# A change to a kernel

A Trainium2 kernel in Tile for eight cores. Each change is traced through the code before it is run; then its result is given, and at the end why.

## The inputs

From the reference program:

~~~python
D_MODEL = 1024
BATCH = 1
SEQ = 256
DEPTH = 2
GRID_W = 64
CTX_LEN = 256
D_FF = 2816
H_RET = 4
RET_DV = D_MODEL // H_RET
RET_DK = RET_DV // 2
RET_CHUNK = 128
H_DIFF = 8
DIFF_DV = D_MODEL // H_DIFF
DIFF_DH = DIFF_DV // 2
Q_BLOCK = 128
ROPE_BASE = 10000.0
RET_DECAY_EXP0 = 5.0
EPS = 1e-6
N_MOD = 9
SPLIT_SIZES = (H_RET * RET_DK, H_RET * RET_DK, H_RET * RET_DV, H_RET * RET_DV,
               H_DIFF * 2 * DIFF_DH, H_DIFF * 2 * DIFF_DH, H_DIFF * DIFF_DV, 2 * D_MODEL)
SPLIT_POINTS = tuple(int(v) for v in np.cumsum(SPLIT_SIZES)[:-1])
IN_WIDTH = int(sum(SPLIT_SIZES))
kernel_name = "hybrid_retention_diffattn_dit_block"
_drawn_inputs = setup_float32
def setup_float32(seed: int = 0) -> dict:
    key = jax.random.key(0)
    ks = jax.random.split(key, 15)
    f32 = jnp.float32
    nrm = lambda k, shape, s: s * jax.random.normal(k, shape, f32)
    decay0 = jnp.log(2.0 ** (RET_DECAY_EXP0 + jnp.arange(H_RET, dtype=f32)) - 1.0)
    return {
        "x": nrm(ks[0], (BATCH, SEQ, D_MODEL), 1.0),
        "c": nrm(ks[1], (BATCH, D_MODEL), 1.0),
        "ctx": nrm(ks[2], (BATCH, CTX_LEN, D_MODEL), 1.0),
        "c_ctx": nrm(ks[3], (D_MODEL,), 1.0),
        "w_ada": nrm(ks[4], (DEPTH, D_MODEL, N_MOD * D_MODEL), D_MODEL ** -0.5),
        "b_ada": nrm(ks[5], (DEPTH, N_MOD * D_MODEL), 0.02),
        "norm_w": 1.0 + nrm(ks[6], (DEPTH, 6, D_MODEL), 0.02),
        "ffn_w_in": nrm(ks[7], (DEPTH, 2, D_MODEL, 2 * D_FF), D_MODEL ** -0.5),
        "ffn_w_out": nrm(ks[8], (DEPTH, 2, D_FF, D_MODEL), D_FF ** -0.5),
        "w_in": nrm(ks[9], (DEPTH, D_MODEL, IN_WIDTH), D_MODEL ** -0.5),
        "w_out": nrm(ks[10], (DEPTH, D_MODEL, D_MODEL), D_MODEL ** -0.5),
        "ret_decay_logit": decay0[None, None, :] + nrm(ks[11], (DEPTH, 2, H_RET), 0.1),
        "ret_gn_w": 1.0 + nrm(ks[12], (DEPTH, H_RET * RET_DV), 0.02),
        "diff_lambda": nrm(ks[13], (DEPTH, 4, DIFF_DH), 0.1),
        "diff_subln_w": 1.0 + nrm(ks[14], (DEPTH, DIFF_DV), 0.02),
    }
def setup_float32(seed=0):
    import zlib
    import numpy as np
    out = dict(_drawn_inputs(seed))
    spreads = {}
    factors = {'ret_gn_w': 5.383, 'diff_lambda': 3.055, 'diff_subln_w': 4.861}
    for name, (base, spread) in spreads.items():
        noise = np.random.default_rng([zlib.crc32(name.encode()), seed]).standard_normal(out[name].shape)
        drawn = base * np.exp(spread * noise) if base else spread * noise
        out[name] = jnp.asarray(drawn.astype(out[name].dtype))
    for name, factor in factors.items():
        out[name] = (out[name] * factor).astype(out[name].dtype)
    return out
def setup_inputs():
    return {k: jnp.asarray(v).astype(jnp.bfloat16) for k, v in setup_float32(0).items()}
~~~

## The kernel

This version passes the check below. Parts that the changes do not touch are left out, as marked.

~~~python
import math
import numpy as np
import ml_dtypes
import concourse.bass as bass
from concourse import mybir
from concourse.kernels.custom_comms import mesh
BF = mybir.dt.bfloat16
F32 = mybir.dt.float32
I32 = mybir.dt.int32
ACT = mybir.ActivationFunctionType
OP = mybir.AluOpType
# ... lines 12 to 17 stand in the diff
DFF = 2816
FT = ((0, 128), (128, 128), (256, 96))
AX8 = ("core_a", "core_b", "hbm")
def input_shard_spec():
    return {
        "x": (None, AX8, None),
        "ctx": (None, AX8, None),
        "c": (None, AX8),
        "c_ctx": (AX8,),
        "w_ada": (None, AX8, None),
# ... lines 28 to 30 left out
NTAB = 512 + 1024
def _const_table():
    tab = np.zeros((128, NTAB), np.float64)
    t = np.arange(256)
    p = np.arange(128)
    ang = t[None, :] * (10000.0 ** (-(p % 64) / 64.0))[:, None]
    sgn = np.where(p < 64, 1.0, -1.0)[:, None]
    tab[:, 0:256] = np.cos(ang)
    tab[:, 256:512] = np.sin(ang) * sgn
    rc = (p // 32) % 2
    pos = np.where(rc[:, None] == 0, t[None, :] // 64, t[None, :] % 64)
    ang = pos * (10000.0 ** (-(p % 16) / 16.0))[:, None]
    tab[:, 512:768] = np.cos(ang) * 0.125
    tab[:, 768:1024] = np.cos(ang)
    tab[:, 1024:1280] = np.sin(ang) * 0.125
# ... lines 46 to 105 stand in the diff
            n = (9216 - lo) // 1024
            for i in range(n):
                a = lo + i * 1024
                load(t[:, a:a + 1024], ins["w_ada"][l][:, a:a + 1024])
            adas[l] = t
        def load_ffn_in(l, i):
            t = wp.tile([128, 8, 704], BF, tag=f"fi{(2 * l + i) % 3}", name=f"fi{l}{i}")
            src = ins["ffn_w_in"][l, i].rearrange("(k p) c -> p k c", p=128)
            for k in range(0, 8, 4):
                for h in range(2):
                    load(t[:, k:k + 4, h * 352:(h + 1) * 352],
                         src[:, k:k + 4, bass.ds(pid * 352 + h * DFF, 352)])
            wins[l, i] = t
        def load_ffn_out(l, i):
            t = wp.tile([128, 3, D], BF, tag=f"fo{(2 * l + i) % 3}", name=f"fo{l}{i}")
            src = ins["ffn_w_out"][l, i]
            load(t[:, 0:2, :], src[0:256, :].rearrange("(k p) c -> p k c", p=128))
            load(t[0:96, 2, :], src[256:352, :])
            wouts[l, i] = t
        hd = pid // 2
        odd = pid % 2
        def load_mix(l):
            t = wp.tile([128, 8, 1280], BF, tag="mw", name=f"mw{l}")
            src = ins["w_in"][l].rearrange("(k p) c -> p k c", p=128)
            offs = [hd * 128, hd * 128 + 512, pid * 128 + 3072, pid * 128 + 4096,
                    pid * 128 + 1024, None, pid * 128 + 5120, pid * 128 + 2048,
# ... lines 132 to 138 stand in the diff
            mixo[l] = o
        load_ffn_in(0, 0)
        load_ffn_out(0, 0)
        load_ada(0)
        dl = cp.tile([128, 2, 2], BF, name="dl")
        lamv = cp.tile([128, 2, 4, 64], BF, name="lamv")
        wg = cp.tile([128, 2, 2, 128], BF, name="wg")
        for l in range(2):
            load(dl[:, l, :], ins["ret_decay_logit"][l][:, bass.ds(hd, 1)]
                 .rearrange("a b -> b a").partition_broadcast(128))
            load(lamv[:, l, :, :], ins["diff_lambda"][l].unsqueeze(0).partition_broadcast(128))
            load(wg[:, l, 0, :], ins["ret_gn_w"][l:l + 1, bass.ds(pid * 128, 128)].partition_broadcast(128))
            load(wg[:, l, 1, :], ins["diff_subln_w"][l:l + 1, :].partition_broadcast(128))
        load(tab[:], tabd[:, :])
        load_mix(0)
# ... lines 154 to 173 stand in the diff
        S.activation(th0[:], ct_sb[:], ACT.Tanh, scale=0.5)
        sc = cp.tile([128, 2], F32, name="sc")
        V.scalar_tensor_tensor(sc[:], th0[:], 1.0, ct_sb[:], op0=OP.add, op1=OP.mult)
# ... lines 177 to 205 stand in the diff
            m = mod[l]
            V.scalar_tensor_tensor(tmp[:], m[:, (3 * b + 1) * 8:(3 * b + 2) * 8, :], 1.0,
# ... lines 208 to 220 stand in the diff
                Gt = ap.tile([128, 8, 32], BF, tag=f"coG{s}", name="co")
                S.copy(Gt[:], tmp[:, :, s].unsqueeze(2).broadcast_to([128, 8, 32]))
                coef["G", l, b, s] = Gt
# ... lines 224 to 235 stand in the diff
            for it in range(2):
                a = sp.tile(shape, F32, tag="nw_a" + tag, name="nw_a")
# ... lines 238 to 284 stand in the diff
                        PE.matmul(ps[:, c2, :], lhsT=wt(i, c), rhs=rhs(i),
                                  start=(i == 0), stop=(i == len(kt) - 1))
# ... lines 287 to 317 stand in the diff
                              start=(k == 0), stop=(k == 7))
            return ps
        def mix(l, s, hT, full):
            isx = s == 0
            w = mixw[l]
# ... lines 323 to 332 stand in the diff
                    S.copy(raw[:], ps[:])
                    t1 = mp.tile([128, 2, 256], BF, tag="t1", name="t1")
                    t2 = mp.tile([128, 2, 256], BF, tag="t2", name="t2")
                    if nm == "r":
                        V.tensor_mul(t1[:], raw[:], cosr.unsqueeze(1).broadcast_to([128, 2, 256]))
# ... lines 338 to 344 stand in the diff
                    V.tensor_add(o[:], t1[:], t2[:])
                elif nm == "d" and full:
                    S.mul(o[:, 0, :], ps[:, 0, :], 0.125)
                    S.copy(o[:, 1, :], ps[:, 1, :])
                else:
# ... lines 350 to 373 stand in the diff
            krT, kdT = qk["r"][:, n - 1, :], qk["d"][:, n - 1, :]
            kv[s] = (krT, kdT, vt)
            if not full:
                return None
            qrT, qdT = qk["r"][:, 0, :], qk["d"][:, 0, :]
            srcs = [kv[1] + (mcx[l],), kv[0] + (mxx[l],)] if isx else [kv[1] + (mxx[l],)]
# ... lines 380 to 449 stand in the diff
            V.tensor_copy(mT[:], pT[:])
# ... lines 451 to 453 left out
        def setup_mix():
            dlf = cp.tile([128, 4], F32, name="dlf")
            V.tensor_copy(dlf[:], dl[:].rearrange("p l d -> p (l d)"))
            dab = cp.tile([128, 4], F32, name="dab")
            V.tensor_scalar(dab[:], dlf[:], -1.0, None, op0=OP.mult)
            V.tensor_tensor(dab[:], dab[:], dlf[:], op=OP.max)
# ... lines 460 to 466 left out
            lsum = cp.tile([128, 4], F32, name="lsum")
            V.tensor_reduce(lsum[:], lprod[:].rearrange("p l a d -> p (l a) d"), axis=AX.X, op=OP.add)
            S.activation(lsum[:], lsum[:], ACT.Exp)
            nlam = cp.tile([128, 2], F32, name="nlam")
# ... lines 471 to 473 left out
            for l in range(2):
                V.tensor_scalar(nlam[:, l:l + 1], nlam[:, l:l + 1], -lam_init[l], None, op0=OP.add)
            wgs = cp.tile([128, 2, 2, 128], BF, name="wgs")
# ... lines 477 to 484 stand in the diff
            mxx, mcx, mk = {}, {}, {}
            for l in range(2):
                mxx[l] = cp.tile([128, 2, 256], BF, name=f"mxx{l}")
                mcx[l] = cp.tile([128, 2, 256], BF, name=f"mcx{l}")
            for i, (dst, sgn, off, cmp) in enumerate(((mxx, 1.0, 0.0, OP.is_ge), (mxx, -1.0, 0.0, OP.is_le),
                                                      (mcx, 1.0, 256.0, None), (mcx, -1.0, 256.0, None))):
                dd = qp.tile([128, 2, 256], F32, tag=f"src{i % 2}", name="dd")
                V.tensor_scalar(dd[:], dist[:], sgn, off, op0=OP.mult, op1=OP.max if cmp else OP.add)
                if cmp:
                    mk = mp.tile([128, 2, 256], BF, tag="raw", name="mk")
                    V.tensor_scalar(mk[:], dist[:], 0.0, None, op0=cmp)
                for l in range(2):
# ... lines 497 to 500 left out
                    if i % 2:
                        V.tensor_add(dst[l][:], dst[l][:], e[:])
            P_.update(lg=lg, nlam=nlam, wgs=wgs, mxx=mxx, mcx=mcx)
        ada(0, 0, 16, adaA)
        coef_ab(0, 0)
        hs = {s: pre(0, 0, s) for s in (1, 0)}
        for l in range(2):
            last = l == 1
            ys = {}
# ... lines 510 to 515 stand in the diff
            post(l, 0, 1, ys[1])
# ... lines 517 to 530 stand in the diff
# ... lines 531 to 533 left out
            if not last:
# ... lines 535 to 546 stand in the diff
            post(l, 2, 0, ys[0])
            if not last:
# ... lines 549 to 561 stand in the diff
~~~

## The check

Each version is built for the chip and then run in the instruction-level simulator with its race detector on. The run must end, and the outputs must be finite and agree with the reference within bounds. A version can fail by a data race, a semaphore race, a deadlock, NaN or inf, wrong values, a read of memory that it has not written, or a refusal by the build. The simulator fills memory that was never written with NaN and refuses most reads of bytes that still belong to an earlier tile. Tile gives a tile its slot at its first write; tiles of one tag take their slots in the order in which the code first writes them, while other ready work may be reordered; a deadlock over slots is found when the kernel is built.

## Change 1, to the kernel above

~~~diff
--- before.py
+++ after.py
@@ -12,6 +12,8 @@
 AX = mybir.AxisListType
 G8 = [list(range(8))]
 EPS = 1e-6
+RC2, RCA, RCB = 0.37551552, -3.3344152, 4.9974213
+MAGIC = float(0x5F3759DF)
 D = 1024
 NCT = 8
 T = 256
@@ -46,60 +48,229 @@
     tab[:, 1280:1536] = np.sin(ang)
     return tab.astype(ml_dtypes.bfloat16)
 def _ident_table():
-    tab = np.zeros((128, 384), np.float64)
+    tab = np.zeros((128, 576), np.float64)
     tab[:, 0:128] = np.eye(128)
-    tab[:, 128:256] = 1.0
+    tab[:, 128:256] = 1.0 / D
+    tab[:, 512:576] = 1.0
+    hi = float(np.float64(EPS).astype(ml_dtypes.bfloat16))
+    tab[0, 384:512], tab[1, 384:512] = hi, EPS - hi
     for m in range(128):
         first = (m // 16) % 2 == 0
         tab[m + 16 if first else m - 16, 256 + m] = -1.0 if first else 1.0
     return tab.astype(ml_dtypes.bfloat16)
+class _Eng:
+    def __init__(self, rec, real, name):
+        self._r, self._e, self._n = rec, real, name
+    def __getattr__(self, m):
+        f = getattr(self._e, m)
+        return lambda *a, **k: self._r.add(self._n, f, m, a, k)
+def _is_ap(x):
+    return hasattr(x, "tensor") and hasattr(x, "shape")
+def _n(x):
+    return int(np.prod(list(x.shape)[1:])) if len(x.shape) > 1 else 1
+def _psum(x):
+    return x.space == bass.MemoryType.PSUM
+def _region(a):
+    ps, pn = a.ap[0]
+    ps = max(ps, 1)
+    p0, off = divmod(a.offset, ps)
+    m = 1
+    for st, n in sorted(a.ap[1:]):
+        if st == 0 or n == 1:
+            continue
+        if m == (1 << st) - 1 or (st == 1 and m == 1):
+            m = (1 << (st * n)) - 1
+        else:
+            m = sum(m << (st * i) for i in range(n))
+    return p0, p0 + pn, m << off
+def _hit(a, b):
+    return a[0] < b[1] and b[0] < a[1] and (a[2] & b[2]) != 0
+class _Rec:
+    LAT = {"PE": 200, "DVE": 150, "ACT": 155, "POOL": 0, "SP": 0, "GP": 200}
+    def __init__(self):
+        self.ops, self.hist, self.slots, self.first, self.gone = [], {}, {}, {}, set()
+    def tile(self, pool, bufs, shape, dt, tag=None, name=None):
+        t = pool.tile(shape, dt, tag=tag or name, name=name)
+        key = (id(pool), tag or name)
+        seq = self.slots.setdefault(key, [])
+        nm = t[:].tensor.name
+        if len(seq) >= bufs:
+            self.first[nm] = seq[-bufs]
+        seq.append(nm)
+        return t
+    def add(self, eng, f, m, args, kw, reads=None, writes=None, dur=None, done=None, dma=0):
+        if reads is None:
+            out = kw.get("out", args[0] if args else None)
+            writes = [out] + ([kw["accum_out"]] if kw.get("accum_out") is not None else [])
+            rest = list(args[(0 if "out" in kw else 1):]) + [v for k, v in kw.items() if k not in ("out", "accum_out")]
+            reads = [a for a in rest if _is_ap(a)]
+        if dur is None:
+            dur = self.cost(eng, m, writes[0], reads, kw)
+        i = len(self.ops)
+        deps = set()
+        sp = eng == "SP"
+        regs = [(a.tensor.name, _region(a)) for a in reads], [(a.tensor.name, _region(a)) for a in writes]
+        for nm, r in regs[0]:
+            assert nm not in self.gone, nm
+            deps.update(j for j, w, q in self.hist.get(nm, ()) if w and _hit(r, q))
+        for nm, r in regs[1]:
+            h = self.hist.get(nm)
+            if nm in self.first:
+                self.gone.add(self.first[nm])
+            if nm in self.first:
+                deps.update(j for j, _, _ in self.hist.get(self.first[nm], ()))
+            deps.update(j for j, _, q in (h or ()) if _hit(r, q) or (eng == "PE" and self.ops[j]["e"] == "PE"))
+        for nm, r in regs[0]:
+            self.hist.setdefault(nm, []).append((i, False, r))
+        for nm, r in regs[1]:
+            self.hist.setdefault(nm, []).append((i, True, r))
+        self.ops.append(dict(e=eng, f=f, m=m, a=args, k=kw, d=dur, done=done if done is not None else dur, deps=deps, dma=dma,
+                             w=writes[0].tensor.name))
+        return i
+    @staticmethod
+    def cost(eng, m, out, reads, kw):
+        n = _n(out)
+        if eng == "PE":
+            n = _n(kw["rhs"]) if "rhs" in kw else int(reads[0].shape[0])
+            return max(n, 32) / 1.95
+        n = max([n] + [_n(r) for r in reads])
+        if eng == "ACT":
+            return 51 + n / 1.2 + (0 if _psum(reads[0]) else 43) + (60 if kw.get("accum_out") is not None else 0)
+        if eng == "DVE":
+            sb = not any(_psum(r) for r in reads if _n(r) > 1) and not _psum(out)
+            two = sb and all(mybir.dt.size(r.dtype) == 2 for r in reads + [out] if _n(r) > 1)
+            if m in ("tensor_mul", "tensor_add", "tensor_sub", "tensor_tensor"):
+                n = n / 2 if two else n
+            elif m in ("tensor_scalar", "tensor_copy"):
+                n = n / 4 if two else (n / 2 if sb else n)
+            elif m == "reciprocal":
+                n = 8 * n
+            return 69 + n / 0.96
+        return 300
+    def emit(self):
+        ops = self.ops
+        n = len(ops)
+        succ = [[] for _ in range(n)]
+        for i, o in enumerate(ops):
+            for j in o["deps"]:
+                succ[j].append(i)
+        bl = [0.0] * n
+        for i in range(n - 1, -1, -1):
+            o = ops[i]
+            t = o["done"] + self.LAT[o["e"]]
+            bl[i] = max([t] + [bl[j] + t for j in succ[i]])
+        left = [len(o["deps"]) for o in ops]
+        fin = [0.0] * n
+        free = dict.fromkeys(self.LAT, 0.0)
+        dma = 0.0
+        sp_next = [i for i, o in enumerate(ops) if o["e"] == "SP"]
+        spp = 0
+        ready = {i for i in range(n) if left[i] == 0}
+        order = []
+        while ready:
+            best, bk = None, None
+            cand = []
+            for i in ready:
+                o = ops[i]
+                if o["e"] == "SP" and i != sp_next[spp]:
+                    continue
+                est = free[o["e"]]
+                for j in o["deps"]:
+                    p = ops[j]
+                    same = p["e"] == o["e"]
+                    lat = 0 if same and o["e"] == "PE" else self.LAT[p["e"]]
+                    if p["done"] == p["d"] and same and o["e"] in ("POOL", "SP"):
+                        lat = 0
+                    est = max(est, fin[j] + lat)
+                cand.append((est, i))
+            m = min(c[0] for c in cand)
+            est, i = max((c for c in cand if c[0] <= m + 30), key=lambda c: bl[c[1]])
+            o = ops[i]
+            if o["dma"]:
+                st = max(est + (400 if o["e"] == "POOL" else 1300), dma)
+                dma = st + o["dma"]
+                fin[i] = max(est + o["done"], dma + 700)
+                free[o["e"]] = est + o["d"]
+            else:
+                fin[i] = est + o["done"]
+                free[o["e"]] = est + o["d"]
+            if o["e"] == "SP":
+                spp += 1
+            o["t"] = est
+            order.append(i)
+            ready.discard(i)
+            for j in succ[i]:
+                left[j] -= 1
+                if left[j] == 0:
+                    ready.add(j)
+        assert len(order) == n
+        order.sort(key=lambda i: ops[i]["t"])
+        for i in order:
+            o = ops[i]
+            o["f"](*o["a"], **o["k"])
+        return max(fin)
 def kernel(tc, ins, outs):
     nc = tc.nc
     pid = nc.sync.partition_id()
-    V, S, PE, SP = nc.vector, nc.scalar, nc.tensor, nc.sync
+    R = _Rec()
+    V, S, PE = _Eng(R, nc.vector, "DVE"), _Eng(R, nc.scalar, "ACT"), _Eng(R, nc.tensor, "PE")
+    GP = _Eng(R, nc.gpsimd, "POOL")
     import contextlib
     with contextlib.ExitStack() as es:
-        wp = es.enter_context(tc.tile_pool(name="wp", bufs=1))
-        cp = es.enter_context(tc.tile_pool(name="cp", bufs=1))
-        ap = es.enter_context(tc.tile_pool(name="ap", bufs=2))
-        qp = es.enter_context(tc.tile_pool(name="qp", bufs=1))
-        mp = es.enter_context(tc.tile_pool(name="mp", bufs=2))
-        sp = es.enter_context(tc.tile_pool(name="sp", bufs=3))
-        psA = es.enter_context(tc.tile_pool(name="psA", bufs=3, space=bass.MemoryType.PSUM))
-        psY = es.enter_context(tc.tile_pool(name="psY", bufs=2, space=bass.MemoryType.PSUM))
-        psB = es.enter_context(tc.tile_pool(name="psB", bufs=2, space=bass.MemoryType.PSUM))
-        psS = es.enter_context(tc.tile_pool(name="psS", bufs=1, space=bass.MemoryType.PSUM))
-        def psum(pool, shape, dt=F32, tag="p"):
-            return pool.tile(shape, dt, tag=tag, name=tag)
+        BUFS = {"wp": 1, "cp": 1, "ap": 2, "qp": 1, "mp": 1, "sp": 1}
+        pools = {n: es.enter_context(tc.tile_pool(name=n, bufs=b)) for n, b in BUFS.items()}
+        PB = {0: 3, 1: 3, "S": 1, "M": 1}
+        pps = {n: es.enter_context(tc.tile_pool(name=f"ps{n}", bufs=b, space=bass.MemoryType.PSUM))
+               for n, b in PB.items()}
+        class _Pool:
+            def __init__(self, n):
+                self.n = n
+            def tile(self, shape, dt, tag=None, name=None):
+                return R.tile(pools[self.n], BUFS[self.n], shape, dt, tag=tag, name=name)
+        wp, cp, ap, qp, mp, sp = (_Pool(n) for n in ("wp", "cp", "ap", "qp", "mp", "sp"))
+        def psum(p, shape, dt=F32):
+            return R.tile(pps[p], PB[p], shape, dt, tag="p", name="p")
+        def nbytes(x):
+            return int(np.prod(list(x.shape))) * mybir.dt.size(x.dtype)
         idd = nc.inline_tensor(_ident_table(), name="identtab")
         tabd = nc.inline_tensor(_const_table(), name="consttab")
-        idt = cp.tile([128, 384], BF, name="idt")
+        idt = cp.tile([128, 576], BF, name="idt")
         tab = cp.tile([128, NTAB], BF, name="tab")
         xin = cp.tile([32, 2, D], BF, name="xin")
         cin = cp.tile([2, 128], BF, name="cin")
         adaA = wp.tile([128, 2048], BF, name="adaA")
         rows = cp.tile([96, 3, 128], BF, name="rows")
-        S.dma_start(out=adaA[:, 0:1024], in_=ins["w_ada"][0][:, 0:1024])
-        S.dma_start(out=cin[0:1, :], in_=ins["c"][:, :])
-        S.dma_start(out=cin[1:2, :], in_=ins["c_ctx"][:].unsqueeze(0))
-        S.dma_start(out=idt[:], in_=idd[:, :])
-        S.dma_start(out=adaA[:, 1024:2048], in_=ins["w_ada"][0][:, 1024:2048])
-        S.dma_start(out=xin[:, 1, :], in_=ins["ctx"][0])
-        S.dma_start(out=xin[:, 0, :], in_=ins["x"][0])
-        S.dma_start(out=rows[:, 0, :], in_=ins["norm_w"].rearrange("l n (c p) -> (l n c) p", p=128))
+        def early(out, in_):
+            R.add("SP", lambda: nc.scalar.dma_start(out=out, in_=in_), "dma", (), {}, reads=[], writes=[out],
+                  dur=60, done=1900, dma=max(100, nbytes(out) / 330))
+        early(adaA[:, 0:1024], ins["w_ada"][0][:, 0:1024])
+        early(cin[0:1, :], ins["c"][:, :])
+        early(cin[1:2, :], ins["c_ctx"][:].unsqueeze(0))
+        early(idt[:], idd[:, :])
+        early(adaA[:, 1024:2048], ins["w_ada"][0][:, 1024:2048])
+        early(xin[:, 1, :], ins["ctx"][0])
+        early(xin[:, 0, :], ins["x"][0])
+        early(rows[:, 0, :], ins["norm_w"].rearrange("l n (c p) -> (l n c) p", p=128))
         for l in range(2):
-            S.dma_start(out=rows[0:72, 1 + l, :], in_=ins["b_ada"][l].rearrange("(j p) -> j p", p=128))
-        ident, ones, rotm = idt[:, 0:128], idt[:, 128:256], idt[:, 256:384]
+            early(rows[0:72, 1 + l, :], ins["b_ada"][l].rearrange("(j p) -> j p", p=128))
+        ident, onesd, rotm = idt[:, 0:128], idt[:, 128:256], idt[:, 256:384]
+        epsr, one2 = idt[0:2, 384:512], idt[0:2, 512:544]
         adas, wins, wouts, mixw, mixo = {}, {}, {}, {}, {}
-        chain = []
+        chain, loads = [], []
         depth = [4]
-        def load(out, in_):
-            d = SP.dma_start(out=out, in_=in_)
-            if len(chain) >= depth[0]:
-                tc.add_manual_dep(d.ins, chain[-depth[0]].ins.name,
-                                  mybir.DependencyInfo(mybir.DependencyClass.Sync, mybir.DependencyReason.DATA),
-                                  reason="pace")
-            chain.append(d)
+        def load(out, in_, eff=1.0):
+            d = depth[0]
+            def go():
+                i = nc.sync.dma_start(out=out, in_=in_)
+                if len(chain) >= d:
+                    tc.add_manual_dep(i.ins, chain[-d].ins.name,
+                                      mybir.DependencyInfo(mybir.DependencyClass.Sync, mybir.DependencyReason.DATA),
+                                      reason="pace")
+                chain.append(i)
+            k = R.add("SP", go, "dma", (), {}, reads=[], writes=[out], dur=60, done=1900, dma=max(100, eff * nbytes(out) / 330))
+            if len(loads) >= d:
+                R.ops[k]["deps"].add(loads[-d])
+            loads.append(k)
         def load_ada(l):
             t = wp.tile([128, 9216], BF, tag="ada", name=f"ada{l}")
             lo = 2048 if l == 0 else 0
@@ -132,7 +303,7 @@
                     pid * 128 + 6144, pid * 128 + 7168]
             offs[5] = hd * 256 + (1 - odd) * 128 + 1024
             for j in [0, 1, 2, 3, 4, 5, 6, 7, 8, 9]:
-                load(t[:, :, j * 128:(j + 1) * 128], src[:, :, bass.ds(offs[j], 128)])
+                load(t[:, :, j * 128:(j + 1) * 128], src[:, :, bass.ds(offs[j], 128)], 2.0)
             mixw[l] = t
             o = wp.tile([128, D], BF, name=f"mo{l}")
             load(o[:], ins["w_out"][l])
@@ -154,20 +325,14 @@
         depth[0] = 2
         load_ffn_in(0, 1)
         load_ffn_out(0, 1)
-        load_ada(1)
-        load_ffn_in(1, 0)
-        load_ffn_out(1, 0)
-        load_mix(1)
-        load_ffn_in(1, 1)
-        load_ffn_out(1, 1)
         cosr, sinr = tab[:, 0:256], tab[:, 256:512]
         cosd = tab[:, 512:1024].rearrange("p (n t) -> p n t", n=2)
         sind = tab[:, 1024:1536].rearrange("p (n t) -> p n t", n=2)
-        def tr(pool, in_, pp, ff):
-            t = psum(pool, [ff, pp], BF)
+        def tr(in_, pp, ff):
+            t = psum("M", [ff, pp], BF)
             PE.transpose(t[:], in_, ident[0:pp, 0:pp])
             return t
-        cT = tr(psB, cin[:], 2, 128)
+        cT = tr(cin[:], 2, 128)
         ct_sb = cp.tile([128, 2], F32, name="ct_sb")
         V.tensor_copy(ct_sb[:], cT[:])
         th0 = cp.tile([128, 2], F32, name="th0")
@@ -177,29 +342,35 @@
         scb = cp.tile([128, 2], BF, name="scb")
         V.tensor_scalar(scb[:], sc[:], 0.5, None, op0=OP.mult)
         nwT = cp.tile([128, 2, 6, 8], F32, name="nwT")
-        pt = tr(psB, rows[0:96, 0, :], 96, 128)
+        pt = tr(rows[0:96, 0, :], 96, 128)
         V.tensor_copy(nwT[:].rearrange("p l n c -> p (l n c)"), pt[:])
         baT = cp.tile([128, 2, 72], F32, name="baT")
         for l in range(2):
-            pt = tr(psB, rows[0:72, 1 + l, :], 72, 128)
+            pt = tr(rows[0:72, 1 + l, :], 72, 128)
             V.tensor_copy(baT[:, l, :], pt[:])
         mod = {}
         for l in range(2):
             mod[l] = cp.tile([128, 72, 2], F32, name=f"mod{l}")
         def ada(l, lo, hi, wt):
             n = hi - lo
-            ps = psum(psS, [128, n, 2], tag="s")
+            ps = psum("M", [128, n, 2])
             for j in range(n):
                 PE.matmul(ps[:, j, :], lhsT=wt[:, (lo + j) * 128:(lo + j + 1) * 128], rhs=scb[:],
                           start=True, stop=True)
             part = qp.tile([128, n, 2], F32, tag="adp", name="adp")
             S.copy(part[:], ps[:])
             allp = qp.tile([128, 8, n, 2], F32, tag="adall", name="adall")
-            mesh.tile_mesh_einops_device(tc, allp[:], part[:], repeat="R p j s -> S p R j s",
-                                         replica_groups=G8, stream="a")
+            gather(allp[:], part[:], "R p j s -> S p R j s", "a")
             V.tensor_reduce(mod[l][:, lo:hi, :], allp[:].rearrange("p r j s -> p j s r"), axis=AX.X, op=OP.add)
             V.tensor_tensor(mod[l][:, lo:hi, :], mod[l][:, lo:hi, :],
                             baT[:, l, lo:hi].unsqueeze(2).broadcast_to([128, n, 2]), op=OP.add)
+        def gather(dst, src, pat, stream):
+            R.add("POOL", lambda: mesh.tile_mesh_einops_device(tc, dst, src, repeat=pat, replica_groups=G8, stream=stream),
+                  "ag", (), {}, reads=[src], writes=[dst], dur=120, done=2400, dma=max(300, nbytes(dst) / 360))
+        def scatter(dst, src, stream):
+            R.add("POOL", lambda: mesh.tile_mesh_einops_device(tc, dst, src, reduce="R p S f -> S p f", op=OP.add,
+                                                               replica_groups=G8, stream=stream),
+                  "rs", (), {}, reads=[src], writes=[dst], dur=800, done=4500, dma=nbytes(src) / 180)
         coef = {}
         def coef_ab(l, b, streams=(0, 1)):
             tmp = sp.tile([128, 8, 2], F32, tag="ctmp", name="ctmp")
@@ -208,13 +379,13 @@
                                    nwT[:, l, 2 * b, :].unsqueeze(2).broadcast_to([128, 8, 2]), op0=OP.add, op1=OP.mult)
             for s in streams:
                 A = ap.tile([128, 8, 32], BF, tag=f"coA{s}", name="co")
-                S.copy(A[:], tmp[:, :, s].unsqueeze(2).broadcast_to([128, 8, 32]))
+                S.mul(A[:], tmp[:, :, s].unsqueeze(2).broadcast_to([128, 8, 32]), RC2)
                 B = ap.tile([128, 8, 32], BF, tag=f"coB{s}", name="co")
                 S.copy(B[:], m[:, 24 * b:24 * b + 8, s].unsqueeze(2).broadcast_to([128, 8, 32]))
                 coef["A", l, b, s], coef["B", l, b, s] = A, B
         def coef_g(l, b, streams=(0, 1)):
             tmp = sp.tile([128, 8, 2], F32, tag="ctmp", name="ctmp")
-            V.scalar_tensor_tensor(tmp[:], mod[l][:, (3 * b + 2) * 8:(3 * b + 3) * 8, :], (1.0 if b == 1 else 0.5),
+            V.scalar_tensor_tensor(tmp[:], mod[l][:, (3 * b + 2) * 8:(3 * b + 3) * 8, :], (RC2 if b == 1 else 0.5 * RC2),
                                    nwT[:, l, 2 * b + 1, :].unsqueeze(2).broadcast_to([128, 8, 2]),
                                    op0=OP.mult, op1=OP.mult)
             for s in streams:
@@ -224,12 +395,11 @@
         xres = {}
         for s in (1, 0):
             xt = cp.tile([128, 8, 32], F32, name=f"xr{s}")
-            pt = psum(psB, [128, 8, 32], BF)
+            pt = psum(s, [128, 8, 32], BF)
             for c in range(8):
                 PE.transpose(pt[:, c, :], xin[:, s, c * 128:(c + 1) * 128], ident[0:32, 0:32])
             V.tensor_copy(xt[:], pt[:])
             xres[s] = xt
-        MAGIC = float(0x5F3759DF)
         def newton(out, m, shape, tag):
             y = sp.tile(shape, F32, tag="nw_y" + tag, name="nw_y")
             V.tensor_scalar(y[:].bitcast(I32), m.bitcast(I32), -0.5, MAGIC, op0=OP.mult, op1=OP.add)
@@ -238,47 +408,53 @@
                 V.tensor_mul(a[:], y[:], y[:])
                 V.scalar_tensor_tensor(a[:], a[:], -0.5, m, op0=OP.mult, op1=OP.mult)
                 if it == 0:
-                    y2 = sp.tile(shape, F32, tag="nw_y" + tag, name="nw_y2")
+                    y2 = sp.tile(shape, F32, tag="nw_z" + tag, name="nw_y2")
                     V.scalar_tensor_tensor(y2[:], a[:], 1.5, y[:], op0=OP.add, op1=OP.mult)
                     y = y2
                 else:
                     V.scalar_tensor_tensor(out, a[:], 1.5, y[:], op0=OP.add, op1=OP.mult)
         def rstd_of(src, s):
-            sq = sp.tile([128, 8, 32], BF, tag="sq", name="sq")
+            sq = sp.tile([128, 8, 32], BF, tag=f"sq{s}", name="sq")
             S.activation(sq[:], src, ACT.Square)
-            st = psum(psS, [128, 32], tag="s")
+            v = psum("S", [128, 32])
+            PE.matmul(v[:], lhsT=epsr, rhs=one2, start=True, stop=False)
             for c in range(8):
-                PE.matmul(st[:], lhsT=ones, rhs=sq[:, c, :], start=(c == 0), stop=(c == 7))
-            m = sp.tile([128, 32], F32, tag="ms", name="ms")
-            V.tensor_scalar(m[:], st[:], 1.0 / D, EPS, op0=OP.mult, op1=OP.add)
-            r = sp.tile([128, 32], BF, tag="rs", name="rs")
-            newton(r[:], m[:], [128, 32], "t")
+                PE.matmul(v[:], lhsT=onesd, rhs=sq[:, c, :], start=False, stop=(c == 7))
+            y0 = sp.tile([128, 32], F32, tag=f"ny{s}", name="ny")
+            V.tensor_scalar(y0[:].bitcast(I32), v[:].bitcast(I32), -0.5, MAGIC, op0=OP.mult, op1=OP.add)
+            a = sp.tile([128, 32], F32, tag=f"na{s}", name="na")
+            V.tensor_mul(a[:], y0[:], y0[:])
+            w = sp.tile([128, 32], F32, tag=f"nw{s}", name="nw")
+            V.tensor_mul(w[:], a[:], v[:])
+            p = sp.tile([128, 32], F32, tag=f"np{s}", name="np")
+            V.scalar_tensor_tensor(p[:], w[:], RCA, w[:], op0=OP.add, op1=OP.mult)
+            r = sp.tile([128, 32], BF, tag=f"nr{s}", name="nr")
+            V.scalar_tensor_tensor(r[:], p[:], RCB, y0[:], op0=OP.add, op1=OP.mult)
             return r[:].unsqueeze(1).broadcast_to([128, 8, 32])
         def post(l, b, s, y):
-            z = sp.tile([128, 8, 32], BF, tag="z", name="z")
+            z = sp.tile([128, 8, 32], BF, tag=f"z{s}", name="z")
             V.tensor_mul(z[:], y, coef["G", l, b, s][:])
             r = rstd_of(y, s)
-            u = sp.tile([128, 8, 32], BF, tag="u", name="u")
+            u = sp.tile([128, 8, 32], BF, tag=f"u{s}", name="u")
             V.tensor_mul(u[:], z[:], r)
             xt = xres[s]
             V.tensor_add(xt[:], xt[:], u[:])
         def pre(l, b, s):
             xt = xres[s]
             r = rstd_of(xt[:], s)
-            xa = sp.tile([128, 8, 32], BF, tag="xa", name="xa")
+            xa = sp.tile([128, 8, 32], BF, tag=f"xa{s}", name="xa")
             V.tensor_mul(xa[:], xt[:], coef["A", l, b, s][:])
-            h1 = sp.tile([128, 8, 32], BF, tag="h1", name="h1")
+            h1 = sp.tile([128, 8, 32], BF, tag=f"h1{s}", name="h1")
             V.tensor_mul(h1[:], xa[:], r)
-            h = sp.tile([128, 8, 32], BF, tag="h", name="h")
+            h = sp.tile([128, 8, 32], BF, tag=f"h{s}", name="h")
             V.tensor_add(h[:], h1[:], coef["B", l, b, s][:])
             hT = qp.tile([128, 8, 8, 32], BF, tag=f"hT{s}", name="hT")
-            mesh.tile_mesh_einops_device(tc, hT[:], h[:], repeat="R p c t -> S p R c t",
-                                         replica_groups=G8, stream=f"s{s}")
+            gather(hT[:], h[:], "R p c t -> S p R c t", f"s{s}")
             return hT
         def out_proj(s, kt, wt, rhs, scale):
             src = qp.tile([128, 8, 8, 32], BF, tag=f"src{s}", name="src")
             for cc in range(4):
-                ps = psum(psY, [128, 2, 256], tag="y")
+                ps = psum(s, [128, 2, 256])
                 for c2 in range(2):
                     c = cc * 2 + c2
                     for i, (k, kn) in enumerate(kt):
@@ -287,31 +463,28 @@
                 S.mul(src[:, :, cc * 2:cc * 2 + 2, :].rearrange("p r c t -> p c r t"),
                       ps[:].rearrange("p c (r t) -> p c r t", t=32), scale)
             y = ap.tile([128, 8, 32], BF, tag=f"y{s}", name="y")
-            mesh.tile_mesh_einops_device(tc, y[:].rearrange("p c t -> p (c t)"),
-                                         src[:].rearrange("p r c t -> p r (c t)"),
-                                         reduce="R p S f -> S p f", op=OP.add,
-                                         replica_groups=G8, stream=f"s{s}")
+            scatter(y[:].rearrange("p c t -> p (c t)"), src[:].rearrange("p r c t -> p r (c t)"), f"s{s}")
             return y[:]
         def ffn(l, i, s, hT):
             w, wo = wins[l, i], wouts[l, i]
-            hid = ap.tile([128, 3, 256], BF, tag=f"hid{s}", name="hid")
+            hid = sp.tile([128, 3, 256], BF, tag=f"hid{s}", name="hid")
             for j, (f0, fn) in enumerate(FT):
-                ps = psum(psA, [128, 2, 256])
+                ps = psum(s, [128, 2, 256])
                 for half in range(2):
                     for k in range(8):
                         PE.matmul(ps[0:fn, half, :], lhsT=w[:, k, half * 352 + f0:half * 352 + f0 + fn],
                                   rhs=hT[:, :, k, :], start=(k == 0), stop=(k == 7))
-                th = sp.tile([128, 256], BF, tag="th", name="th")
+                th = sp.tile([128, 256], BF, tag=f"th{s}", name="th")
                 S.activation(th[0:fn, :], ps[0:fn, 0, :], ACT.Tanh, scale=0.5)
-                u = sp.tile([128, 256], BF, tag="hu", name="hu")
+                u = sp.tile([128, 256], BF, tag=f"hu{s}", name="hu")
                 V.scalar_tensor_tensor(u[0:fn, :], th[0:fn, :], 1.0, ps[0:fn, 0, :], op0=OP.add, op1=OP.mult)
                 V.tensor_mul(hid[0:fn, j, :], u[0:fn, :], ps[0:fn, 1, :])
             return out_proj(s, FT, lambda i2, c: wo[0:FT[i2][1], i2, c * 128:(c + 1) * 128],
                             lambda i2: hid[0:FT[i2][1], i2, :], 0.5)
         kv = {}
-        def proj_fm(l, hT, cols):
+        def proj_fm(l, s, hT, cols):
             w = mixw[l]
-            ps = psum(psA, [128, len(cols), 256])
+            ps = psum(s, [128, len(cols), 256])
             for n, c in enumerate(cols):
                 for k in range(8):
                     PE.matmul(ps[:, n, :], lhsT=w[:, k, c * 128:(c + 1) * 128], rhs=hT[:, :, k, :],
@@ -323,10 +496,10 @@
             nlam, wgs, mxx, mcx = (P_[q] for q in ("nlam", "wgs", "mxx", "mcx")) if full else (None, None, None, None)
             n = 2 if full else 1
             qk = {}
-            hC = qp.tile([128, 8, 256], BF, tag="hC", name="hC")
+            hC = qp.tile([128, 8, 256], BF, tag=f"hC{s}", name="hC")
             V.tensor_copy(hC[:].rearrange("p c (r t) -> p c r t", t=32), hT[:].rearrange("p r c t -> p c r t"))
             for nm, cols in (("r", (0, 1)), ("d", (2, 3))):
-                ps = proj_fm(l, hT, cols if full else cols[1:])
+                ps = proj_fm(l, s, hT, cols if full else cols[1:])
                 o = qp.tile([128, n, 256], BF, tag=f"qk{nm}{s}", name="qk")
                 if isx:
                     raw = mp.tile([128, 2, 256], BF, tag="raw", name="raw")
@@ -338,7 +511,7 @@
                         V.tensor_mul(t2[0:64], raw[64:128], sinr[64:128].unsqueeze(1).broadcast_to([64, 2, 256]))
                         V.tensor_mul(t2[64:128], raw[0:64], sinr[0:64].unsqueeze(1).broadcast_to([64, 2, 256]))
                     else:
-                        pr = psum(psB, [128, 2, 256])
+                        pr = psum(s, [128, 2, 256])
                         PE.matmul(pr[:], lhsT=rotm, rhs=raw[:], start=True, stop=True)
                         V.tensor_mul(t1[:], raw[:], cosd)
                         V.tensor_mul(t2[:], pr[:], sind)
@@ -350,24 +523,24 @@
                     S.copy(o[:], ps[:])
                 qk[nm] = o
             vt = qp.tile([128, 2, 384], BF, tag=f"v{s}", name="vt")
-            U = mp.tile([128, 2, 2, 128], BF, tag="U", name="U") if full else None
+            U = mp.tile([128, 2, 2, 128], BF, tag=f"U{s}", name="U") if full else None
             for t in range(2):
-                ps = psum(psA, [128, 384])
+                ps = psum(s, [128, 384])
                 for k in range(8):
                     PE.matmul(ps[:], lhsT=hC[:, k, t * 128:(t + 1) * 128], rhs=w[:, k, 512:896],
                               start=(k == 0), stop=(k == 7))
                 S.copy(vt[:, t, :], ps[:])
                 if not full:
                     continue
-                pg = psum(psA, [128, 384])
+                pg = psum(s, [128, 384])
                 for k in range(8):
                     PE.matmul(pg[:], lhsT=hC[:, k, t * 128:(t + 1) * 128], rhs=w[:, k, 896:1280],
                               start=(k == 0), stop=(k == 7))
-                th = mp.tile([128, 384], BF, tag="gth", name="gth")
+                th = mp.tile([128, 384], BF, tag=f"gth{s}", name="gth")
                 S.activation(th[:], pg[:], ACT.Tanh, scale=0.5)
-                u1 = mp.tile([128, 128], BF, tag="gu", name="gu")
+                u1 = mp.tile([128, 128], BF, tag=f"gu{s}", name="gu")
                 V.scalar_tensor_tensor(u1[:], th[:, 0:128], 1.0, pg[:, 0:128], op0=OP.add, op1=OP.mult)
-                u2 = mp.tile([128, 128], BF, tag="gu2", name="gu2")
+                u2 = mp.tile([128, 128], BF, tag=f"gu2{s}", name="gu2")
                 V.scalar_tensor_tensor(u2[:], th[:, 128:256], 1.0, u1[:], op0=OP.add, op1=OP.mult)
                 V.tensor_mul(U[:, t, 0, :], u2[:], wgs[:, l, 0, :])
                 V.scalar_tensor_tensor(U[:, t, 1, :], th[:, 256:384], 1.0, wgs[:, l, 1, :], op0=OP.add, op1=OP.mult)
@@ -380,70 +553,70 @@
             ns = len(srcs)
             ST = qp.tile([128, 2 * ns, 256], BF, tag=f"ST{s}", name="ST")
             for g, (kr, _, _, M) in enumerate(srcs):
-                ps = psum(psB, [128, 2, 256])
+                ps = psum(s, [128, 2, 256])
                 for st in range(2):
                     PE.matmul(ps[:, st, :], lhsT=kr[:, st * 128:(st + 1) * 128], rhs=qrT, start=True, stop=True)
                 V.tensor_mul(ST[:, 2 * g:2 * g + 2, :], ps[:], M[:])
-            py = psum(psB, [128, 2, 256])
+            py = psum(s, [128, 2, 256])
             for t in range(2):
                 for st in range(2 * ns):
                     PE.matmul(py[:, t, :], lhsT=ST[:, st, t * 128:(t + 1) * 128],
                               rhs=srcs[st // 2][2][:, st % 2, 0:256], start=(st == 0), stop=(st == 2 * ns - 1))
-            ms = sp.tile([128, 4], F32, tag="mms", name="mms")
-            mv = sp.tile([128, 2, 2], F32, tag="mv", name="mv")
-            ysb = mp.tile([128, 2, 128], F32, tag="ysb", name="ysb")
+            ms = sp.tile([128, 4], F32, tag=f"mms{s}", name="mms")
+            mv = sp.tile([128, 2, 2], F32, tag=f"mv{s}", name="mv")
+            ysb = mp.tile([128, 2, 128], F32, tag=f"ysb{s}", name="ysb")
             for t in range(2):
-                bs = sp.tile([128, 6], F32, tag="bs", name="bs")
+                bs = sp.tile([128, 6], F32, tag=f"bs{s}", name="bs")
                 V.bn_stats(bs[:], py[:, t, :])
                 V.bn_aggr(mv[:, t, :], bs[:])
             S.copy(ysb[:], py[:, :, 0:128])
             V.tensor_scalar(ms[:, 0:2], mv[:, :, 1], EPS, None, op0=OP.add)
-            po = psum(psB, [128, 2, 128], tag="p")
-            Z = sp.tile([128, 4], F32, tag="Z", name="Z")
-            P = {}
+            po = psum("M", [128, 2, 128])
+            P, Z = {}, {}
             for t in range(2):
+                Z[t] = sp.tile([128, 2], F32, tag=f"Z{t}{s}", name="Z")
                 for c in range(2):
-                    ps = psum(psA, [128, ns * 256])
+                    ps = psum(s, [128, ns * 256])
                     for g in range(ns):
                         PE.matmul(ps[:, g * 256:(g + 1) * 256], lhsT=qdT[64 * c:64 * c + 64, t * 128:(t + 1) * 128],
                                   rhs=srcs[g][1][64 * c:64 * c + 64, :],
                                   start=True, stop=True)
-                    nm = sp.tile([128, 1], F32, tag="nm", name="nm")
+                    nm = sp.tile([128, 1], F32, tag=f"nm{s}", name="nm")
                     V.reduce_max(nm[:], ps[:], axis=AX.X, negate=True)
-                    p = qp.tile([128, ns * 256], BF, tag=f"P{t}{c}", name="P")
-                    S.activation(p[:], ps[:], ACT.Exp, bias=nm[:], accum_out=Z[:, 2 * t + c:2 * t + c + 1])
+                    p = qp.tile([128, ns * 256], BF, tag=f"P{t}{c}{s}", name="P")
+                    S.activation(p[:], ps[:], ACT.Exp, bias=nm[:], accum_out=Z[t][:, c:c + 1])
                     P[t, c] = p
             for t in range(2):
-                rz = sp.tile([128, 2], F32, tag="rz", name="rz")
-                V.reciprocal(rz[:], Z[:, 2 * t:2 * t + 2])
+                rz = sp.tile([128, 2], F32, tag=f"rz{s}", name="rz")
+                V.reciprocal(rz[:], Z[t][:])
                 V.tensor_mul(rz[:, 1:2], rz[:, 1:2], nlam[:, l:l + 1])
-                Dg = mp.tile([128, 2, 128], BF, tag="Dg", name="Dg")
+                Dg = mp.tile([128, 2, 128], BF, tag=f"Dg{s}", name="Dg")
                 for c in range(2):
                     V.tensor_scalar(Dg[:, c, :], ident, rz[:, c:c + 1], None, op0=OP.mult)
-                pa = psum(psY, [128, 2 * ns, 128], tag="y")
+                pa = psum(s, [128, 2 * ns, 128])
                 for st in range(2 * ns):
                     for c in range(2):
                         PE.matmul(pa[:, st, :], lhsT=P[t, c][:, st * 128:(st + 1) * 128], rhs=Dg[:, c, :],
                                   start=(c == 0), stop=(c == 1))
-                at = mp.tile([128, 2 * ns, 128], BF, tag="at", name="at")
+                at = mp.tile([128, 2 * ns, 128], BF, tag=f"at{s}", name="at")
                 V.tensor_copy(at[:], pa[:])
                 for st in range(2 * ns):
                     PE.matmul(po[:, t, :], lhsT=at[:, st, :], rhs=srcs[st // 2][2][:, st % 2, 256:384],
                               start=(st == 0), stop=(st == 2 * ns - 1))
-            msd = sp.tile([128, 2], F32, tag="msd", name="msd")
+            msd = sp.tile([128, 2], F32, tag=f"msd{s}", name="msd")
             for t in range(2):
-                junk = mp.tile([128, 128], BF, tag="junk", name="junk")
+                junk = mp.tile([128, 128], BF, tag=f"junk{s}", name="junk")
                 S.activation(junk[:], po[:, t, :], ACT.Square, scale=128.0 ** -0.5, accum_out=msd[:, t:t + 1])
             V.tensor_scalar(ms[:, 2:4], msd[:], EPS, None, op0=OP.add)
-            rn = sp.tile([128, 4], F32, tag="rn", name="rn")
-            newton(rn[:], ms[:], [128, 4], "m")
+            rn = sp.tile([128, 4], F32, tag=f"rn{s}", name="rn")
+            newton(rn[:], ms[:], [128, 4], f"m{s}")
             mT = qp.tile([128, 256], BF, tag=f"mT{s}", name="mT")
-            pT = psum(psB, [128, 256], BF)
+            pT = psum(s, [128, 256], BF)
             for t in range(2):
-                yn = mp.tile([128, 128], BF, tag="yn", name="yn")
+                yn = mp.tile([128, 128], BF, tag=f"yn{s}", name="yn")
                 V.tensor_scalar(yn[:], ysb[:, t, :], mv[:, t, 0:1], rn[:, t:t + 1], op0=OP.subtract, op1=OP.mult)
                 V.tensor_mul(yn[:], yn[:], U[:, t, 0, :])
-                m2 = mp.tile([128, 128], BF, tag="m2", name="m2")
+                m2 = mp.tile([128, 128], BF, tag=f"m2{s}", name="m2")
                 V.scalar_tensor_tensor(m2[:], po[:, t, :], rn[:, 2 + t:3 + t], U[:, t, 1, :], op0=OP.mult, op1=OP.mult)
                 V.tensor_add(m2[:], m2[:], yn[:])
                 PE.transpose(pT[:, t * 128:(t + 1) * 128], m2[:], ident)
@@ -477,8 +650,8 @@
             for l in range(2):
                 V.tensor_scalar(wgs[:, l, 0, :], wg[:, l, 0, :], 0.25, None, op0=OP.mult)
                 V.tensor_scalar(wgs[:, l, 1, :], wg[:, l, 1, :], 0.5 * (1.0 - lam_init[l]), None, op0=OP.mult)
-            dist = qp.tile([128, 2, 256], F32, tag="hC", name="dist")
-            nc.gpsimd.iota(dist[:], pattern=[[-128, 2], [1, 256]], base=0, channel_multiplier=-1,
+            dist = qp.tile([128, 2, 256], F32, tag="hC0", name="dist")
+            GP.iota(dist[:], pattern=[[-128, 2], [1, 256]], base=0, channel_multiplier=-1,
                            allow_small_or_imprecise_dtypes=True)
             lnk = cp.tile([128, 1], F32, name="lnk")
             V.memset(lnk[:], -0.5 * math.log(128.0))
@@ -510,6 +683,9 @@
             ys[1] = ffn(l, 0, 1, hs[1])
             if l == 0:
                 ada(0, 16, 72, adas[0])
+                load_ada(1)
+                load_ffn_in(1, 0)
+                load_ffn_out(1, 0)
                 coef_g(0, 0)
                 coef_ab(0, 1)
             ys[0] = ffn(l, 0, 0, hs[0])
@@ -517,14 +693,20 @@
             hs[1] = pre(l, 1, 1)
             if l == 0:
                 setup_mix()
-                coef_g(0, 1)
-                coef_ab(0, 2)
-                coef_g(0, 2)
             post(l, 0, 0, ys[0])
             hs[0] = pre(l, 1, 0)
             ys[1] = mix(l, 1, hs[1], not last)
             ys[0] = mix(l, 0, hs[0], True)
+            if l == 1:
+                coef_g(1, 1, (0,))
+                coef_ab(1, 2, (0,))
+                coef_g(1, 2, (0,))
             if l == 0:
+                load_mix(1)
+                load_ffn_in(1, 1)
+                load_ffn_out(1, 1)
+                coef_g(0, 1)
+                coef_ab(0, 2)
                 ada(1, 0, 72, adas[1])
             if not last:
                 post(l, 1, 1, ys[1])
@@ -535,12 +717,10 @@
                 ys[1] = ffn(l, 1, 1, hs[1])
             ys[0] = ffn(l, 1, 0, hs[0])
             if l == 0:
+                coef_g(0, 2)
                 coef_ab(1, 0)
                 coef_g(1, 0)
                 coef_ab(1, 1)
-                coef_g(1, 1, (0,))
-                coef_ab(1, 2, (0,))
-                coef_g(1, 2, (0,))
             if not last:
                 post(l, 2, 1, ys[1])
                 hs[1] = pre(l + 1, 0, 1)
@@ -549,13 +729,16 @@
                 hs[0] = pre(l + 1, 0, 0)
         xb = cp.tile([128, 8, 32], BF, name="xb")
         V.tensor_copy(xb[:], xres[0][:])
-        pt = psum(psB, [32, 8, 128], BF)
+        pt = psum(0, [32, 8, 128], BF)
         for c in range(8):
             PE.transpose(pt[:, c, :], xb[:, c, :], ident)
-        xo = cp.tile([32, D], BF, name="xo")
+        xo = qp.tile([32, D], BF, tag="src0", name="xo")
         S.copy(xo[:], pt[:].rearrange("t c f -> t (c f)"))
         fin = wp.tile([32, 8, D], BF, tag="ada", name="fin")
-        mesh.tile_mesh_einops_device(tc, fin[:], xo[:], repeat="R p f -> S p R f", replica_groups=G8, stream="s0")
+        gather(fin[:], xo[:], "R p f -> S p R f", "s0")
+        with tc.manual_schedule():
+            est = R.emit()
+        print("model", est)
         ov = outs[0][0].rearrange("(r p) f -> p r f", p=32)
-        SP.dma_start(out=ov[:, 0:4, :], in_=fin[:, 0:4, :])
-        S.dma_start(out=ov[:, 4:8, :], in_=fin[:, 4:8, :])
+        nc.sync.dma_start(out=ov[:, 0:4, :], in_=fin[:, 0:4, :])
+        nc.scalar.dma_start(out=ov[:, 4:8, :], in_=fin[:, 4:8, :])
~~~

### Trace

1. Hunks in order.
 - Constants RC2, RCA, RCB and MAGIC are added.
 - The ident table grows to 576 columns.
 - `_Eng`/`_Rec` record every op and `emit` replays them in a modelled order.
 - Pools: `mp` 2→1, `sp` 3→1, PSUM regrouped as {0:3, 1:3, S:1, M:1}.
 - Early loads and `load` are deferred. Weight loads for layer 1 move into the loop.
 - `ada`, `pre` and `out_proj` use `gather`/`scatter`.
 - `coef_ab` and `coef_g` carry RC2, and several coef calls move.
 - `rstd_of` has a new polynomial and an eps matmul.
 - Tags gain `{s}`. `Z` becomes two tiles. `dist` takes tag `hC0`, `xo` takes tag `src0`.
 - `R.emit()` runs under `tc.manual_schedule()`.

2. Ident table. `tab[:, 128:256] = 1.0 / D` is 2^-10, exact in bf16. Row 0 of 384:512 holds hi and row 1 holds EPS - hi; columns 512:576 are 1. `epsr` is [2,128] and `one2` is [2,32], so the K=2 matmul gives hi + (EPS - hi) = 1e-6 on all 128 x 32 outputs. The rotation columns are 256..383, so nothing overlaps.

3. rstd. The eps matmul has `start=True, stop=False`; then c = 0..7 add sq/1024 with `start=False`, stop at 7. Per the Trainium skill on PSUM, the first sets the written bits over its columns and the rest accumulate: v = mean + eps. Is the polynomial scaled rightly? With w = y0²v = 1: 1 - 3.3344152 + 4.9974213 = 2.6630061; times 0.37551552 is 1.0000. RC2 sits once in A (`S.mul(..., RC2)`) and once in G (`RC2 if b == 1 else 0.5 * RC2`); B has none. `pre` uses A·r, `post` uses G·r, so each product carries RC2 exactly once. `w` reads one PSUM input, `v`, beside SBUF `a`; `y0` reads PSUM as a 4-byte type. Legal for VectorE. The mix norm keeps the two-iteration `newton`, with no RC2.

4. newton with `sp` at one slot. y holds `nw_y`, y2 now holds `nw_z`, so y2's write can read y. The it=1 `a` replaces the it=0 `a`, whose last reader is the y2 write. Holds.

5. Does the recorder keep true dependences? A read takes deps on overlapping writers; a write takes deps on every overlapping access. PE writes to one tile are also ordered whatever the region, so a later `start=True` cannot slip inside another group of that bank. A first write of a new tile depends on all history of `seq[-bufs]`. `_region` on [128,8,32]: steps sorted 1 then 32 give a 256-bit mask; step 0 is skipped; a permuted view sorts back to the same mask. A bitcast I32/F32 keeps element size. `accum_out` is counted as a write; `bias=nm[:]` falls into `rest` and is a read.

6. Emission order. `est` is at least `fin[j] + lat` for every dep, and `fin` exceeds `t`, so sorting by `t` keeps producers first. SP ops go strictly by `sp_next`, so `chain[-d]` at replay names the same load as `loads[-d]`, early loads being in neither list. The final two DMAs are issued after emit.

7. Slots under reorder. For PSUM pool 0 with 3 slots, tile 4 waits for tile 1's accesses, 5 for 2, 6 for 3. Even if 5 is written before 4, each of the three chains has one live tile, so at most three are live in emission order; with slots taken from a free pool one is free. Can a tile be read after its replacement is written? In mix, py is read by bn_stats and the ysb copy before the four score tiles. ps and pg are two at once. po sits in M from its matmuls to the m2 reads; no other M tile is requested in between, since ada(1) comes after both mixes. No violation.

8. PSUM totals: 3+3+1+1 = 8 banks. Largest tiles: [128,2,256] fp32 is 2048 bytes, [32,8,128] bf16 2048, ada n=72 576. Each fits a bank. PE writing one half of py while VectorE reads the other is a same-bank pair that Tile serialises within a tensor.

9. Moved loads. `load_ada(1)` follows `ada(0, 16, 72, adas[0])`, so its write depends on those matmuls. `load_ffn_in(1,0)` has tag fi2, unused before. `load_mix(1)` comes after both layer-0 mixes, the last readers of mw printed. `load_ffn_in(1,1)` has index 3%3 = 0, after ffn(0,0). `fin` reuses "ada" after ada(1). All are recorded before their readers.

10. Moved coefs, two slots per tag.
 - A: (0,2) evicts (0,0), read by pre(0,0). (1,0) evicts (0,1), read by pre(0,1). (1,1) evicts (0,2). (1,2) evicts (1,0).
 - Lines 531 to 533 are left out; post(l,1,0) and pre(l,2,·) must stand there, since ffn(l,1,·) needs fresh hs.
 - G: (0,1) is recorded after the mixes and before post(0,1,1). (0,2) precedes post(0,2,1) and evicts (0,0). (1,0) evicts (0,1), whose posts are past. (1,1) at l=1 evicts (0,2). (1,2) evicts (1,0), read by post(1,0,0).
 Every key is written before use.

11. Shared tags. `dist` in hC0 is read until i=3 of setup_mix, before mix(0) writes hC. dd on src0/src1 comes after the ffn scatters were recorded, and before the next src. xo on src0 follows the last scatter. mk shares "raw", read in the loop that follows it. Lines 497 to 500 are not visible, so the tag of `e` stays open; with one slot only a same-tag overlap there would hurt.

12. Space, bytes per partition. wp: 4096+18432+33792+18432+20480+4096 = 99328. cp about 22600. ap 8192. qp about 47200. mp: 3072+10752 = 13824. sp about 13250. Total near 204400 against about 208 KiB. About 8 KB free, with mesh staging and unseen tiles not counted.

13. `Z[t]`: each is [128,2], both columns written by accum_out at c = 0 and 1, then read by `V.reciprocal(rz[:], Z[t][:])`. Good. vt, U, P and mT carry `{s}` and have one writer per mix.

14. Collectives. On each stream gather, matmuls, scatter, post and pre form one data chain, so their order per stream is unchanged; stream "a" is ordered through tags adp and adall. All cores record the same program. What the mesh helper does inside is not printed.

15. Recorder naming: `gone` and `first` need distinct tensor names for tiles all called "p". If names repeated, the assert would stop the build; the printed code does not settle it, though the design relies on it.

16. Weighing. No ordering, slot or value fault was found in the printed lines. The riskiest new access is reuse of single-slot tiles under reordered emission; it is closed by `deps.update(j for j, _, _ in self.hist.get(self.first[nm], ()))`. The residue is a builder refusal or a slot deadlock from unseen behaviour. The forecast is a pass.

Verdict before the run: it passes the check (chance of passing: 77 in 100).

### Result

The version passed the check.

## Why change 1 passed

A near version deadlocked:

~~~text
concourse.bass_interp.DeadlockException: Deadlock detected!
Tile mw1_145 (needed by I-1639, InstDMACopy from kernel.py::261) is waiting for a slot of tag 'mw' of pool 'wp' (bufs=1); all of that tag's slots are held by mw0_138.
Tile co_290 (needed by I-1155, InstTensorCopy from kernel.py::207) is waiting for a slot of tag 'coG0' of pool 'ap' (bufs=2); all of that tag's slots are held by co_215, co_282.
If the tiles on a line above must be live at the same time, raise bufs= for their tag or give some of them another tag.
Core 0, ins I-1166, InstActivation from kernel.py::207 deadlocked waiting for instruction I-1155, InstTensorCopy from kernel.py::207 to start in instruction I-1166
[cut]
~~~

From that version to this one (the hunks that bear on the fault; 2 others are left out):

~~~diff
--- before.py
+++ after.py
@@ -89,5 +89,5 @@
     LAT = {"PE": 200, "DVE": 150, "ACT": 155, "POOL": 0, "SP": 0, "GP": 200}
     def __init__(self):
-        self.ops, self.hist, self.slots, self.first = [], {}, {}, {}
+        self.ops, self.hist, self.slots, self.first, self.gone = [], {}, {}, {}, set()
     def tile(self, pool, bufs, shape, dt, tag=None, name=None):
         t = pool.tile(shape, dt, tag=tag or name, name=name)
@@ -112,10 +112,13 @@
         regs = [(a.tensor.name, _region(a)) for a in reads], [(a.tensor.name, _region(a)) for a in writes]
         for nm, r in regs[0]:
+            assert nm not in self.gone, nm
             deps.update(j for j, w, q in self.hist.get(nm, ()) if w and _hit(r, q))
         for nm, r in regs[1]:
             h = self.hist.get(nm)
             if nm in self.first:
+                self.gone.add(self.first[nm])
+            if nm in self.first:
                 deps.update(j for j, _, _ in self.hist.get(self.first[nm], ()))
-            deps.update(j for j, _, q in (h or ()) if _hit(r, q))
+            deps.update(j for j, _, q in (h or ()) if _hit(r, q) or (eng == "PE" and self.ops[j]["e"] == "PE"))
         for nm, r in regs[0]:
             self.hist.setdefault(nm, []).append((i, False, r))
@@ -323,10 +326,4 @@
         load_ffn_in(0, 1)
         load_ffn_out(0, 1)
-        load_ada(1)
-        load_ffn_in(1, 0)
-        load_ffn_out(1, 0)
-        load_mix(1)
-        load_ffn_in(1, 1)
-        load_ffn_out(1, 1)
         cosr, sinr = tab[:, 0:256], tab[:, 256:512]
         cosd = tab[:, 512:1024].rearrange("p (n t) -> p n t", n=2)
@@ -694,12 +694,18 @@
             if l == 0:
                 setup_mix()
-                coef_g(0, 1)
-                coef_ab(0, 2)
-                coef_g(0, 2)
             post(l, 0, 0, ys[0])
             hs[0] = pre(l, 1, 0)
             ys[1] = mix(l, 1, hs[1], not last)
             ys[0] = mix(l, 0, hs[0], True)
+            if l == 1:
+                coef_g(1, 1, (0,))
+                coef_ab(1, 2, (0,))
+                coef_g(1, 2, (0,))
             if l == 0:
+                load_mix(1)
+                load_ffn_in(1, 1)
+                load_ffn_out(1, 1)
+                coef_g(0, 1)
+                coef_ab(0, 2)
                 ada(1, 0, 72, adas[1])
             if not last:
@@ -712,10 +718,8 @@
             ys[0] = ffn(l, 1, 0, hs[0])
             if l == 0:
+                coef_g(0, 2)
                 coef_ab(1, 0)
                 coef_g(1, 0)
                 coef_ab(1, 1)
-                coef_g(1, 1, (0,))
-                coef_ab(1, 2, (0,))
-                coef_g(1, 2, (0,))
             if not last:
                 post(l, 2, 1, ys[1])
~~~

The easiest place to break is slot reuse in a stream whose order `emit` has fixed under `tc.manual_schedule()`. The recorder makes a new tile wait only for accesses of the evicted tile already in `hist`. Every reader of the old tile must therefore be recorded before the new tile's first write.

The near version broke this rule in several places, and the printed message names two. A third shows in the diff: `coef_g(1, 1, (0,))` stood before `post(l, 2, 0, ys[0])`, the reader of the `coG0` tile that it evicts. `coef_g(0, 1)` and `coef_g(0, 2)` stood before `post(l, 0, 0, ys[0])`. Tag `coG0` has two slots, so the third tile evicts the first, whose reader in that post was not yet recorded. The message has `co_290` waiting on `co_215, co_282`, and a later Activation waiting for its copy to start. Likely ACT work that `ys[0]` needs was queued behind that copy. `load_mix(1)` was recorded before either layer-0 mix, which fits `mw1_145` waiting on `mw0_138`.

Here `load_mix(1)` and `coef_g(0, 1)` follow both mixes, and `coef_g(0, 2)` follows `ffn(l, 1, 0, hs[0])`. `assert nm not in self.gone, nm` now rejects such a recording.

The earlier passing kernel also wrote these calls early. It had no fixed order, so Tile could move other ready work ahead of a blocked first write. The rule comes from the code, the check's text and the message.

On a chip. No chip run of this version is shown, and a pass in the simulator leaves that open.

The trace in hindsight. Steps 9 and 10 decided it: they check readers of evicted tiles against the recorded place of the replacement.

Step 16 is false where the reuse "is closed by `deps.update(j for j, _, _ in self.hist.get(self.first[nm], ()))`". The near version has that same line and deadlocked, because it sees only accesses recorded so far. For the `mw` and `coG0` tiles that the message names, the moved calls close the risk, and the assert enforces it.

The pass settles step 15's doubt about tile names, step 11's about the tag of `e`, and step 12's open space total. Step 10 guessed at the left-out lines 531 to 533, and step 14 left the mesh helper open. The sums of steps 3, 8 and 12 recount correctly.

To carry over. When a recorder replays a kernel in a fixed order and derives slot waits from accesses recorded so far, check for each tag, with its slot count, that every reader of the evicted tile is recorded before the first write of the tile that replaces it.
